# A change to a kernel

A Trainium2 kernel in raw Bass. Each change is traced through the code before it is run; then its result is given, and at the end why.

## The inputs

From the reference program:

~~~python
D_MODEL = 1024
BATCH = 1
SEQ = 256
DEPTH = 2
DEC_BATCH = 8
DEC_SEQ = 4
PAST_LEN = 256
PAGE_SIZE = 128
NSA_HEADS = 8
NSA_KV_HEADS = 2
NSA_GROUP = NSA_HEADS // NSA_KV_HEADS
HEAD_DIM = 64
NSA_WIDTH = NSA_HEADS * HEAD_DIM
KV_WIDTH = NSA_KV_HEADS * HEAD_DIM
CMP_BLOCK = 32
CMP_STRIDE = 16
CMP_HIDDEN = 128
SEL_BLOCK = 64
SEL_TOP_N = 16
SEL_FORCE = 1e4
WINDOW = 512
WIN_Q_BLOCK = 128
SEL_Q_BLOCK = 64
REL_BUCKETS = 32
REL_MAX_DIST = 128
M_HEADS = 4
M_HEAD_DIM = 128
M_WIDTH = M_HEADS * M_HEAD_DIM
CONV_W = 4
M_CHUNK = 64
D_FF = 2816
N_EXPERTS = 8
TOP_K = 2
MOE_BLOCK = 128
EPS = 1e-6
IN_WIDTHS = (NSA_WIDTH, KV_WIDTH, KV_WIDTH, KV_WIDTH, KV_WIDTH, KV_WIDTH, KV_WIDTH, 3 * NSA_HEADS, M_WIDTH, M_WIDTH, 2 * M_HEADS, D_MODEL, D_MODEL)
IN_COLS = NSA_WIDTH + 6 * KV_WIDTH + 3 * NSA_HEADS + 2 * M_WIDTH + 2 * M_HEADS + 2 * D_MODEL
kernel_name = 'nsa_mlstm_gated_hybrid_step'
~~~

The reference program's inputs, by name, type and shape:

~~~text
x_prompt: float32 [1, 256, 1024]
x_sample: float32 [8, 4, 1024]
cache_cmp_kv: float32 [2, 20, 128, 2, 2, 64]
cache_slc_kv: float32 [2, 20, 128, 2, 2, 64]
cache_win_kv: float32 [2, 8, 256, 2, 2, 64]
state_mlstm_C: float32 [2, 8, 4, 128, 128]
state_mlstm_n: float32 [2, 8, 4, 128]
state_mlstm_m: float32 [2, 8, 4]
state_mlstm_conv: float32 [2, 8, 3, 512]
page_table: int32 [8, 2]
rel_bias_table: float32 [32, 8]
norm_mix: float32 [2, 1024]
norm_ffn: float32 [2, 1024]
norm_final: float32 [1024]
w_in: float32 [2, 1024, 4384]
cmp_pe: float32 [2, 2, 32, 64]
cmp_w1: float32 [2, 2, 32, 64, 128]
cmp_w2: float32 [2, 2, 128, 64]
m_conv_w: float32 [2, 4, 512]
m_conv_b: float32 [2, 512]
m_qkv: float32 [2, 3, 4, 128, 128]
m_gate_bias: float32 [2, 2, 4]
m_norm: float32 [2, 512]
w_up_a: float32 [2, 512, 1024]
w_up_b: float32 [2, 512, 1024]
w_out: float32 [2, 1024, 1024]
ffn_w1: float32 [1, 1024, 2816]
ffn_w3: float32 [1, 1024, 2816]
ffn_w2: float32 [1, 2816, 1024]
moe_router: float32 [1, 1024, 8]
moe_w1: float32 [1, 8, 1024, 2816]
moe_w3: float32 [1, 8, 1024, 2816]
moe_w2: float32 [1, 8, 2816, 1024]
~~~

## The kernel

This version passes the check below. Parts that the changes do not touch are left out, as marked.

~~~python
from contextlib import ExitStack
import numpy as np
import concourse.bass as bass
from concourse import mybir
ALU = mybir.AluOpType
ACT = mybir.ActivationFunctionType
F32 = mybir.dt.float32
I32 = mybir.dt.int32
F32R = mybir.dt.float32r
AX = mybir.AxisListType
P = 128
D = 1024
KD = D // P
# ... lines 14 to 16 left out
N = T + NS
# ... lines 18 to 47 left out
def constants():
# ... lines 49 to 59 left out
    put("ones", np.ones((P, P)))
# ... lines 61 to 65 left out
    start = np.ones(N)
# ... lines 67 to 71 left out
    put("cvalid", np.stack([r >= 31, np.ones(P)], axis=1))
# ... lines 73 to 79 left out
    put("valid", np.stack([np.ones(P), np.ones(P), r < NS], axis=1))
# ... lines 81 to 121 left out
    def __init__(self, sem, per, first=0, n=None):
        self.sem, self.per, self.first, self.n = sem, per, first, per if n is None else n
    def at(self, l, k=None):
        return l * self.per + self.first + (self.n if k is None else k)
# ... lines 126 to 128 left out
def build(nc, a, outs):
    with ExitStack() as ctx:
# ... lines 131 to 140 left out
        def take(n, at=None):
# ... lines 142 to 153 left out
        hT = take(KD * N).rearrange("p (k n) -> p k n", k=KD)
# ... lines 155 to 182 left out
        xsq = take(KD * N, X_at + 2316).rearrange("p (k n) -> p k n", k=KD)
# ... lines 184 to 249 left out
        at = [RAW_AT]
# ... lines 251 to 264 left out
        at = [RAW_AT]
# ... lines 266 to 274 left out
        yg = [t.rearrange("p k n -> p (k n)")[:, 0:2 * D].rearrange("p (r c) -> p r c", r=2) for t in (hT, xT, hT)]
# ... lines 276 to 287 left out
        sq_out = [t.rearrange("p k n -> p (k n)")[:, 0:D] for t in (hT, xT)]
# ... lines 289 to 298 left out
        destf, gate2 = (rtake(6).rearrange("p (m r) -> p m r", m=3) for _ in range(2))
        nbB = rtake(P)
        gmx, gsum, fss, frs, rsd = (rtake(3) for _ in range(5))
        fsq = rtake(6).rearrange("p (m i) -> p m i", m=3)
        rel, gother = rtake(6), rtake(6)
        nbase, warm = rtake(1), rtake(1)
        Gl, Gr = (xin[:, i * 3 * P:(i + 1) * 3 * P].rearrange("p (m s) -> p m s", m=3) for i in range(2))
        GlT = rtake(N)
        cnt, nblk, estart, eend, nb2 = (rtake(1) for _ in range(5))
        ge1, ge2, Mw, off = (rtake(NITEM) for _ in range(4))
        desti = nc.alloc_sbuf_tensor_at("slots", [P, 6], I32, offset=BASE + 4 * TOT + 128)
        cvec = small[:, 0:2]
        nm = small[:, 2:6].rearrange("p (i r) -> p i r", i=2)
        sums = small[:, 6:10].rearrange("p (i r) -> p i r", i=2)
        gg = small[:, 10:14].rearrange("p (i r) -> p i r", i=2)
        cmx = small[:, 14:22]
        csm = small[:, 22:30]
        m0c = small[:, 30:38]
        snm = small[:, 38:41]
        ssm = small[:, 41:44]
        sgg = small[:, 44:47]
        dn = small[:, 48:51]
        dn2 = small[:, 52:55]
        dn3 = small[:, 56:59]
        mout = small[:, 60:69]
        warm_m = small[:, 69:70]
        gns = take(72).rearrange("p (m c) -> p m c", m=3)
        router = take(KD * NE).rearrange("p (k e) -> p k e", k=KD)
        ps = ctx.enter_context(nc.psum_tensor("ps", [P, 8, 512], F32))
        scr = nc.dram_tensor("bias_scratch", (H, WB), F32)
        gscr = nc.dram_tensor("gate_scratch", (2, NS, 24), F32)
        scr, gscr = scr.ap(), gscr.ap()
        xd = nc.dram_tensor("token_slots", (NITEM * P, D), F32).ap()
        def ev(name, per=1):
            return Event(ctx.enter_context(nc.semaphore(name)), per)
        wl = [ev(f"weights_in_{s}", 10) for s in range(3)]
        s_setup, w8_st, hank = ev("setup_in", 16 * 14).steps(80, 16, 128)
        s_xin = ev("x_in")
        y_st = ev("y_st", 16 * 3)
        pt_in, st_cmp = ev("pages_in"), ev("st_cmp", 16)
# ... lines 339 to 345 stand in the diff
        xg_ev, q_ev, kv_ev, u_ev, cst_ev, uc_d, if_ev, qz_ev = ev("mixer_vector", 26).steps(8, 4, 6, 4, 1, 1, 1, 1)
        cv_ev, gs_ev, o_ev, uc_a, ct_a, kt_ev, lf_a, lf_a2, row_a, hid_ev, kc_a = ev("mixer_scalar", 19).steps(
            1, 1, 4, 1, 5, 1, 1, 1, 1, 2, 1)
        lf_d, ct_d, lf_d2, row_d, c_ev, mqk_ev, hidr_ev, kc_d = ev("compress_vector", 19).steps(1, 4, 1, 1, 2, 8, 1, 1)
        cs_pe, cx_d, cx_a, cx_n, cx_t, pct_ev = (ev("cs_pe", 2), ev("cx_sub", 2), ev("cx_exp", 2), ev("cx_norm", 2),
                                                 ev("cx_tr", 2), ev("pct_ev", 2))
        s_pe, sa_ev, nm_ev, ex_ev, p_ev, t_pe, pt_ev, pv_pe, on_ev = (
            ev("scores_pe", 16), ev("scores_taken", 16), ev("rowmax", 16), ev("probs", 16), ev("probs_gated", 16),
            ev("probsT_pe", 16), ev("probsT_ev", 16), ev("pv_pe", 16), ev("on_ev", 2))
        sw_in = ev("past_in", 28 * 16)
        skt_pe, skt_a, skt_d = ev("skt_pe", 8), ev("skt_evA", 4), ev("skt_evD", 4)
        ss_pe, sadd, snm_ev, sex_ev, sps_ev, st_pe, spt_ev, spv_pe, son_ev = (
            ev("s_scores_pe", 2), ev("s_taken", 2), ev("s_max", 2), ev("s_probs", 2), ev("s_gated", 2),
            ev("s_probsT", 2), ev("s_probsT_ev", 2), ev("s_pv_pe", 2), ev("s_on_ev", 2))
        gsS_st, gsS_in = ev("sample_gates", 32).steps(16, 16)
        m0_in, c0_in, n0_in = ev("m0_in", 16), ev("c0_in", 16), ev("n0_in", 16)
        rt_pe, vt_pe = ev("mlstm_in_tensor", 7).steps(1, 6)
        rt_ev, wcb_ev, vt_ev = ev("mlstm_in_scalar", 5).steps(1, 1, 3)
        ktk_ev = ev("ktok_ev", 3)
        mz_ev = ev("mqz_ev")
        mb_pe, md_ev, me_ev, ma_ev, num_pe, mh_ev = (ev("mb_pe", 4), ev("md_ev", 4), ev("me_ev", 4), ev("ma_ev", 4),
                                                    ev("num_pe", 4), ev("mh_ev", 4))
        cp_pe, om_pe, no_pe = ev("mlstm_out_tensor", 6).steps(1, 4, 1)
        var2_ev, hn_ev, om_ev = ev("mlstm_out_vector", 9).steps(1, 4, 4)
        cp_ev, ms_ev, sd2_ev, no_ev = ev("mlstm_out_scalar", 4).steps(1, 1, 1, 1)
        cn_pe, cn_ev = ev("state_tensor", 4), ev("state_vector", 4)
        vz_ev, cs_ev = ev("vz_ev", 4), ev("c0_scaled", 4)
        gt_pe, gt_ev = ev("channel_gate_pe", 16), ev("channel_gate_ev", 16)
        fa_pe, f_pe, wo_pe = ev("merge_tensor", 24).steps(8, 8, 8)
        fa_ev, f_ev, wo_ev = ev("merge_vector", 24).steps(8, 8, 8)
        st_kv, st_state = ev("st_kv", 16 * 12), ev("st_state", 16 * 8)
        st_win = ev("st_win", 16)
        ff_pe, ff_a, ff_sil, ff_m, ff_h, ff_g = (ev("ff_pe", 22), ev("ff_scaled", 22), ev("ff_silu", 22), ev("ff_mult", 22), ev("ff_high", 22),
                                           ev("ff_low", 22))
        f_in = [ev(f"ffn_in_{i}") for i in range(NFRAW)]
        f_hi, f_lo, hh_ev, hl_ev = ev("ffn_unit_high", 34), ev("ffn_unit_low", 34), ev("rows_high_ev", KD), ev("rows_low_ev", KD)
        fy_pe, fy_ev = ev("fy_pe", 16), ev("fy_ev", 8)
        def fy_at(d):
            return fy_pe.at(0, 4 * (d // 2) + 3 + d % 2)
        def ffn_used(u):
            if u < 22:
                return ff_pe.sem, ff_pe.at(0, 2 * (u // 2) + 2)
            d, part = (u - 22) // 3, (u - 22) % 3
            return fy_pe.sem, fy_pe.at(0, 4 * d + (1, 2, 4)[part])
# ... lines 390 to 412 left out
        ident, ones, rev = c("ident"), c("ones"), c("rev")
# ... lines 414 to 441 left out
        def _(sp):
# ... lines 443 to 464 left out
            def mixer_chunk(l, j):
# ... lines 466 to 469 left out
                if j in cols:
# ... lines 471 to 475 left out
                    elif j == 4:
# ... lines 477 to 481 left out
                elif j == 5:
                    put(s, split(pslot(s, 32, P), a["cmp_w1"][l].rearrange("v (j p) e -> p (v j) e", p=P), (0, 11, 22, 32)))
                elif j == 6:
# ... lines 485 to 487 left out
            def half_chunk(l, name):
# ... lines 489 to 497 left out
                elif kind == "G":
# ... lines 499 to 511 left out
            for l in range(2):
# ... lines 513 to 528 left out
                if l == 0:
# ... lines 530 to 532 left out
                    for u in range(34):
# ... lines 534 to 536 left out
                        elif u == 3:
                            sp.wait_ge(wo_pe.sem, wo_pe.at(0, 4))
                        elif u >= NFRAW:
# ... lines 540 to 544 left out
                        else:
                            (d, part) = ((u - 22) // 3, (u - 22) % 3)
                            f0, f1 = FPART[part], FPART[part + 1]
# ... lines 548 to 575 left out
                    unit(0, "A", 0, 3, 3)
                    sp.wait_ge(st_kv.sem, st_kv.at(1))
                    sp.wait_ge(st_state.sem, st_state.at(1))
                    wf = a["vecs"][V_FFN + 8:V_FFN + 9, :]
                    sp.dma_start(wffn, bass.AP(wf.tensor, wf.offset, [[0, P], [1, D]])).then_inc(wf_in.sem, 16)
                    sp.wait_ge(wo_pe.sem, wo_pe.at(1, 4))
                    unit(0, "A", 0, 2, 2)
                    sp.wait_ge(wo_pe.sem, wo_pe.at(1, 6))
                    unit(0, "A", 1, 0, 4)
                    sp.wait_ge(wo_pe.sem, wo_pe.at(1, 8))
                    unit(0, "A", 1, 1, 5)
                    gf = a["vecs"][V_FIN:V_FIN + 1, :]
                    sp.dma_start(gfin, bass.AP(gf.tensor, gf.offset, [[0, P], [1, D]])).then_inc(gf_in.sem, 16)
                    sp.wait_ge(items.sem, items.at(0))
                    n1 = sp.value_load(itemi[0:1, NITEM + 1:NITEM + 2], min_val=1, max_val=NITEM - 1)
                    with sp.Fori(0, n1) as w:
                        e0 = sp.value_load(itemi[0:1, bass.ds(w, 1)], min_val=0, max_val=NE - 1)
                        e1 = sp.value_load(itemi[0:1, bass.ds(w + 1, 1)], min_val=0, max_val=NE - 1)
                        for i in range(NB_U):
                            u = i + AHEAD
                            kind, ch, j = BODY[u % NB_U]
                            sp.wait_ge(used.sem, NB_U * w + u + 7)
                            sp.sem_inc(asked.sem, 1)
                            unit(e1 if (kind, ch) == ("A", 0) or u >= NB_U else e0, kind, ch, j, (LEAD + u) % NRAW)
                    e0 = sp.value_load(itemi[0:1, bass.ds(n1, 1)], min_val=0, max_val=NE - 1)
                    for u in range(AHEAD, len(LAST)):
                        kind, ch, j = LAST[u]
                        sp.wait_ge(used.sem, NB_U * n1 + u + 7)
                        sp.sem_inc(asked.sem, 1)
                        unit(e0, kind, ch, j, (LEAD + u) % NRAW)
            for m in range(2):
                sp.wait_ge(fo_d.sem, fo_d.at(0, m + 1))
                sp.dma_start(outs["y_p"][0, m * P:m * P + P, :], xo[:, m, :]).then_inc(y_st.sem, 16)
            sp.wait_ge(fo_d.sem, fo_d.at(0, 3))
            sp.dma_start(outs["y_s"].rearrange("b t c -> (b t) c"), xo[0:NS, 2, :]).then_inc(y_st.sem, 16)
            sp.wait_ge(y_st.sem, y_st.at(0))
        @block.tensor
        def _(pe):
            def mm(out, lhsT, rhs, start=True, stop=True):
                return nc.tensor.matmul(out, lhsT, rhs, start=start, stop=stop)
# ... lines 616 to 628 stand in the diff
            m.then_inc(w8_pe.sem, 1)
            tr(ps[:, 2, 0:P], vrow[:, 0:P])
            tr(ps[:, 2, P:P + 24], vrow[0:24, P:2 * P]).then_inc(vt_pe0.sem, 1)
            pe.wait_ge(w8_ev.sem, w8_ev.at(0))
            rs = c("rowsel").rearrange("p (t r) -> p t r", t=TS)
            for t in range(TS):
                mm(ps[:, 3, 0:PAST], rs[0:H, t, :], w8[0:H, 3 - t:3 - t + PAST], t == 0, t == TS - 1)
            for t in range(TS):
                new = w8[0:H, DIM0 - t:DIM0 - t + TS]
                new = bass.AP(new.tensor, new.offset, [new.ap[0], [0, NB], [1, TS]])
                mm(ps[:, 3, PAST:N], rs[0:H, t, :], new, t == 0, t == TS - 1)
            for t in range(TS):
                m = mm(ps[:, 3, N:N + NC_BLK], rs[0:H, t, :], w8[0:H, 34 - t:34 - t + 16 * 14 + 1:16], t == 0, t == TS - 1)
            m.then_inc(bp1_pe.sem, 1)
            pe.wait_ge(s_xin.sem, s_xin.at(0, 80))
            for k in range(KD):
                if k >= 4:
                    pe.wait_ge(xt_ev.sem, xt_ev.at(0, k - 3))
                b = 4 + k % 4
                for m in range(3):
                    i = tr(ps[:, b, m * P:m * P + ROWS[m]], xtok[0:ROWS[m], m, k * P:k * P + P])
                i.then_inc(xt_pe.sem, 1)
            pe.wait_ge(hank.sem, hank.at(0))
            pe.wait_ge(xt_ev.sem, xt_ev.at(0, 8))
            for i in range(4):
                m = mm(ps[:, 4 + i, :], rev, Lh[:, 2 * i:2 * i + 2, 0:T])
            m.then_inc(bp1_pe.sem, 1)
            pe.wait_ge(bp_ev.sem, bp_ev.at(0, 1))
            for q in range(hq):
                m = mm(ps[:, 3, 256 * q:256 * q + 120], rev, Lh[:, :, 159 - P * q:159 - P * q + 225:16])
            m.then_inc(bp1_pe.sem, 1)
            for l in range(2):
                if l == 0:
                    pe.wait_ge(bp_ev.sem, bp_ev.at(0))
                    pe.wait_ge(vt_ev0.sem, vt_ev0.at(0))
                else:
                    pe.wait_ge(fy_ev.sem, fy_ev.at(0))
# ... lines 666 to 677 stand in the diff
                    m = tr(ps[:, 7, h * 24:h * 24 + 24], cvp[0:24, h * P:h * P + P])
                m.then_inc(cv_pe.sem, 1)
                for f in range(2):
                    pe.wait_ge(wl[(1 + f) % 3].sem, mixer_in(l, 1 + f))
                    w = pslot(1 + f, KD, KV_HALF)
                    for m in range(3):
                        b = (4 + 3 * f + m) % 8
                        if b < 2:
                            pe.wait_ge(q_ev.sem, q_ev.at(l, b + 1))
                        elif b == 7:
                            pe.wait_ge(cv_ev.sem, cv_ev.at(l))
                        for k in range(KD):
                            if f == 0 and m == 0:
                                pe.wait_ge(h_ev.sem, h_ev.at(2 * l, k + 1))
                            i = mm(ps[0:ROWS[m], b, 0:KV_HALF], hT[:, k, m * P:m * P + ROWS[m]], w[:, k, :], k == 0, k == KD - 1)
                        i.then_inc(kv_pe.sem, 1)
                pe.wait_ge(wl[0].sem, mixer_in(l, 3))
                w = pslot(0, KD, 512)
                for h in range(MH):
                    if h < 2:
                        pe.wait_ge(q_ev.sem, q_ev.at(l, 3 + h))
                    else:
                        pe.wait_ge(kv_ev.sem, kv_ev.at(l, h - 1))
                    for k in range(KD):
                        m = mm(ps[:, 2 + h, 0:N], w[:, k, h * P:h * P + P], hT[:, k, :], k == 0, k == KD - 1)
                    m.then_inc(u_pe.sem, 1)
                pe.wait_ge(wl[1].sem, mixer_in(l, 4))
                w = pslot(1, KD, 548)
                for h in range(MH):
                    pe.wait_ge(kv_ev.sem, kv_ev.at(l, 3 + h))
                    for k in range(KD):
                        m = mm(ps[:, (6 + h) % 8, 0:N], w[:, k, h * P:h * P + P], hT[:, k, :], k == 0, k == KD - 1)
                    m.then_inc(o_pe.sem, 1)
                pe.wait_ge(u_ev.sem, u_ev.at(l))
                for k in range(KD):
                    m = mm(ps[0:36, 2, 0:N], w[:, k, 512:548], hT[:, k, :], k == 0, k == KD - 1)
                m.then_inc(if_pe.sem, 1)
                pe.wait_ge(cmp_in.sem, cmp_in.at(l))
                for s in range(9):
                    if s >= 2:
# ... lines 718 to 763 left out
                def gate_tile(n, bank, part=None):
# ... lines 765 to 767 left out
                    if n >= 2 and part != 1:
                        pe.wait_ge(gt_ev.sem, gt_ev.at(l, n - 1))
                    for k in range(KD) if part is None else range(4 * part, 4 * part + 4):
                        m = mm(ps[:, bank, 0:N], w[:, k, (d % 2) * P:(d % 2) * P + P], hT[:, k, :], k == 0, k == KD - 1)
                    if part != 0:
# ... lines 773 to 854 left out
                def sample_values(t, bank, gate, gate_bank):
                    pe.wait_ge(spt_ev.sem, spt_ev.at(l, t + 1))
                    mm(ps[:, bank, 0:P], VcS[0:64, t, :], PTn[0:64, 2 * P:3 * P], True, False)
                    for b in range(4):
                        for r in range(2):
                            for g in range(2):
                                mm(ps[:, bank, 32 * b:32 * b + 32], swV[:, r, b, g, :], PTs[:, r, g, 32 * b:32 * b + 32],
                                   False, False)
                            gate_part(gate, gate_bank, 2 * b + r)
                    for r in range(2):
                        x = 384 + 256 * r
                        m = mm(ps[:, bank, 0:P], kv[0:NS, 2, x:x + P], PTn[0:NS, r * P:r * P + P], False, r == 1)
                    m.then_inc(spv_pe.sem, 1)
                def gate_part(n, bank, k):
# ... lines 869 to 873 left out
                    m = mm(ps[:, bank, 0:N], w[:, k, (d % 2) * P:(d % 2) * P + P], hT[:, k, :], k == 0, k == KD - 1)
# ... lines 875 to 931 left out
                def up_half(x, d, bank):
# ... lines 933 to 935 left out
                    for k in range(4):
                        m = mm(ps[:, bank, 0:N], w[:, 4 * x + k, (d % 2) * P:(d % 2) * P + P], src[:, k, :], k == 0, k == 3)
# ... lines 938 to 987 left out
                    if h == 3:
                        pe.wait_ge(fa_ev.sem, fa_ev.at(l, 7))
                    for m in range(3):
                        i = tr(ps[:, OM_BANK[h], m * P:m * P + ROWS[m]], hm[0:ROWS[m], m, h, :])
                    i.then_inc(om_pe.sem, 1)
                pe.wait_ge(fa_ev.sem, fa_ev.at(l))
                pe.wait_ge(om_ev.sem, om_ev.at(l))
                for d in range(8):
                    if d >= 2:
                        pe.wait_ge(f_ev.sem, f_ev.at(l, d - 1))
                    up_half(1, d, 5 - d % 2)
                    if d in (0, 2, 4):
                        state_update(1 + d // 2)
                    if d == 6:
                        pe.wait_ge(cn_ev.sem, cn_ev.at(l))
                        tr(ps[0:NS, 3, 0:P], C0[:, :, :, 128:129].rearrange("p b h e -> p (b h e)"))
                        tr(ps[0:MH, 3, P:2 * P], Cp[:, :, 128:129].rearrange("p h e -> p (h e)"))
                        for h in range(MH):
                            m = tr(ps[0:27, 6, h * P:h * P + P], cstage[:, h, :])
                        m.then_inc(no_pe.sem, 1)
                pe.wait_ge(f_ev.sem, f_ev.at(l))
                pe.wait_ge(no_ev.sem, no_ev.at(l))
                def by_tokens(k):
                    pe.wait_ge(wo_ev.sem, wo_ev.at(1, k + 1))
                    for m in range(3):
                        n = ROWS[m]
                        i = tr(ps[0:n, 2 + 2 * m + k // 4, (k % 4) * P:(k % 4) * P + P], xT[:, k, m * P:m * P + n])
                    if k % 4 == 3:
                        i.then_inc(xt2_pe.sem, 1)
                    i = mm(ps[64:72, 6, 0:N], router[:, k, :], xT[:, k, :], k == 0, k == KD - 1)
                    if k == KD - 1:
                        i.then_inc(lgt_pe.sem, 1)
                for d in range(8):
                    sem, at, w = in_of(f"W{d // 2}", l)
                    pe.wait_ge(sem, at)
                    if d >= 4 and l == 0:
                        pe.wait_ge(wo_ev.sem, wo_ev.at(l, d - 3))
                    if d >= 2 and l == 1:
                        pe.wait_ge(wo_ev.sem, wo_ev.at(l, d - 1))
                    b = d % 4 if l == 0 else d % 2
# ... lines 1028 to 1036 stand in the diff
                        mm(o, wh, xh, first, False)
                        mm(o, wh, xl, False, False)
                        return mm(o, wlo, xh, False, last)
                    for f in range(22):
                        b = 1 + 2 * (f % 3)
                        if f >= 3:
                            pe.wait_ge(ff_m.sem, ff_m.at(0, f - 2))
                        for x in range(2):
                            u = f - f % 2 + x
                            wh, wlo = (t.rearrange("p (k x) -> p k x", k=KD)[:, :, (f % 2) * P:(f % 2) * P + P]
                                       for t in (fhi[u % NFHI], flow[u % NFRAW]))
                            if f % 2 == 0:
                                pe.wait_ge(f_lo.sem, f_lo.at(0, u + 1))
                            if f < 2:
                                pe.wait_ge(wo_ev.sem, wo_ev.at(0, 6 + x if f == 0 else 8))
                            for k in range(KD):
                                if f == 0 and x == 0:
                                    pe.wait_ge(hl_ev.sem, hl_ev.at(0, k + 1))
# ... lines 1055 to 1061 stand in the diff
                            pe.wait_ge(fy_ev.sem, fy_ev.at(0, d - 2))
                        for part in range(3):
                            u = 22 + 3 * (d // 2) + part
                            f0, f1 = FPART[part], FPART[part + 1]
                            pe.wait_ge(f_lo.sem, f_lo.at(0, u + 1))
                            if d == 0:
                                pe.wait_ge(ff_g.sem, ff_g.at(0, f1))
                            for i in range(2):
                                wh, wlo = (t[:, 0:256 * (f1 - f0)].rearrange("p (f x) -> p f x", x=256)[:, :, i * P:i * P + P]
                                           for t in (fhi[u % NFHI], flow[u % NFRAW]))
                                for f in range(f0, f1):
                                    m = triple(ps[:, YBANK[(d + i) % 4], 0:N], wh[:, f - f0, :], wlo[:, f - f0, :],
# ... lines 1074 to 1081 stand in the diff
                    pe.sem_inc(used.sem, 8)
                    pe.wait_ge(lgt_d.sem, lgt_d.at(0))
                    for m in range(3):
                        i = nc.tensor.transpose(ps[0:ROWS[m], 0, 320 + 8 * m:328 + 8 * m], srow[64:72, m * P:m * P + ROWS[m]],
                                                ident[64:72, 64:72])
                    i.then_inc(lg_pe.sem, 1)
                    pe.wait_ge(xt2_ev.sem, xt2_ev.at(0))
                    pe.wait_ge(sel_d.sem, sel_d.at(0))
                    for m in range(3):
                        n = ROWS[m]
                        for j in range(m):
                            mm(ps[0:n, 6, 64 + 8 * m:72 + 8 * m], ones[:, 0:n], sel[:, j, :], j == 0, False)
                        mm(ps[0:n, 6, 64 + 8 * m:72 + 8 * m], c("tri")[0:n, 0:n], sel[0:n, m, :], m == 0, True)
                    for m in range(3):
                        i = mm(ps[0:NE, 6, 96:97], sel[0:ROWS[m], m, :], ones[0:ROWS[m], 0:1], m == 0, m == 2)
                    i.then_inc(pos_pe.sem, 1)
                    pe.wait_ge(x0_d.sem, x0_d.at(0))
                    for k in range(KD):
                        for m in range(3):
                            n = ROWS[m]
                            i = mm(ps[:, 4 + k // 4, (k % 4) * P:(k % 4) * P + P], h2[0:n, m, k * P:k * P + P], Sel0[0:n, m, :],
                                   m == 0, m == 2)
                    i.then_inc(x_pe.sem, 1)
                    pe.wait_ge(pos_d.sem, pos_d.at(0))
                    mm(ps[0:NE, 6, 100:101], c("etri")[0:NE, :], nblk[0:NE, :])
                    for m in range(3):
                        mm(ps[0:ROWS[m], 6, 104 + 8 * m:112 + 8 * m], nbB[0:NE, 0:ROWS[m]], c("etri")[0:NE, :])
                    mm(ps[:, 6, 148:149], nbB[0:NE, :], ones[0:NE, 0:1]).then_inc(nb_pe.sem, 1)
                    def turn_item():
                        for k in range(KD):
                            i = tr(ps[:, 4 + k // 4, (k % 4) * P:(k % 4) * P + P], xin[:, k * P:k * P + P])
                        i.then_inc(x_pe.sem, 1)
                    def product(o, xh, xl, wh, wlo, first, last):
                        mm(o, xh, wh, first, False)
                        mm(o, xh, wlo, False, False)
                        return mm(o, xl, wh, False, last)
                    def up(c, j, g):
                        n = 2 * CHW[c]
                        wh, wlo = (t[:, 0:2 * n].rearrange("p (k n) -> p k n", k=2) for t in (Wh[g % 3], Wl[g % NRAW]))
                        for i in range(2):
# ... lines 1122 to 1141 left out
                    def item(w, units):
                        turn_gated(w, 0)
                        for u, (kind, c, j) in enumerate(units):
# ... lines 1145 to 1148 left out
                            elif (kind, c, j) == ("C", 2, 0):
# ... lines 1150 to 1164 left out
                    for j in range(LEAD):
                        pe.wait_ge(lo.sem, j + 1)
                        up(0, j, j)
                        if j == 0:
                            pe.wait_ge(nb_d.sem, nb_d.at(0))
                            mm(ps[0:1, 6, 128:128 + NITEM], c("eidx")[0:NE, :], Mw[0:NE, :])
                            mm(ps[0:1, 6, 128 + NITEM:129 + NITEM], nblk[0:NE, :], ones[0:NE, 0:1]).then_inc(it_pe.sem, 1)
# ... lines 1172 to 1185 left out
        def _(act):
# ... lines 1187 to 1190 left out
            def norm(idx, done=None, k0=0):
                if done is None:
                    act.wait_ge(xt_ev.sem, xt_ev.at(0, 8))
                for k in range(k0, KD):
                    if done is not None:
                        act.wait_ge(done.sem, done.at(idx // 2 if idx % 2 else 0, k + 1))
                    fn(hT[:, k, :], xT[:, k, :], ACT.Square).then_inc(sq_ev.sem, 1)
                act.wait_ge(var_ev.sem, var_ev.at(idx))
                fn(srow, srow, ACT.Sqrt).then_inc(sd_ev.sem, 1)
                act.wait_ge(cv_pe.sem, cv_pe.at(idx // 2))
                copy(uext[:, :, T + 3:UE].rearrange("p h (b x) -> p h b x", b=NB)[:, :, :, 0:3],
                     ps[:, 7, 0:96].rearrange("p (h b x) -> p h b x", h=MH, b=NB)).then_inc(cv_ev.sem, 1)
# ... lines 1203 to 1207 left out
            for l in range(2):
                if l == 0:
                    fn(warm_m, c("eps"), ACT.Sqrt)
                norm(2 * l, fy_ev if l == 1 else None, 6 * l)
# ... lines 1212 to 1245 left out
                def gate_tanh(n, bank):
                    x, d = GATE_TILES[n]
                    act.wait_ge(gt_pe.sem, gt_pe.at(l, n + 1))
                    fn(gsig[d // 4][:, x, d % 4, :], ps[:, bank, 0:N], ACT.Tanh, scale=0.5).then_inc(gt_ev.sem, 1)
# ... lines 1250 to 1348 left out
                if l == 0:
# ... lines 1350 to 1358 left out
                    for k in range(KD):
                        act.wait_ge(h_ev.sem, h_ev.at(1, k + 1))
                        copy(hTh[k], hT[:, k, :]).then_inc(hh_ev.sem, 1)
                        act.wait_ge(wo_ev.sem, wo_ev.at(0, k + 1))
                        fn(xsq[:, k, :], xT[:, k, :], ACT.Square).then_inc(sq_ev.sem, 1)
# ... lines 1364 to 1367 left out
                    act.wait_ge(var_ev.sem, var_ev.at(1))
                    fn(srow, srow, ACT.Sqrt).then_inc(sd_ev.sem, 1)
# ... lines 1370 to 1381 left out
                    for u in range(26, 34):
# ... lines 1383 to 1385 left out
                        if u in (28, 31, 33):
                            for k in (2 * ((u - 26) // 3), 2 * ((u - 26) // 3) + 1):
                                act.wait_ge(fy_ev.sem, fy_ev.at(0, k + 1))
                                fn(hT[:, k, :], xT[:, k, :], ACT.Square).then_inc(sq_ev.sem, 1)
                else:
# ... lines 1391 to 1464 left out
                    def square_rows(i):
                        for m in range(3):
                            n = ROWS[m]
                            e = fn(hT.rearrange("p k n -> p (k n)")[0:n, 512 * m:512 * m + 512], ps[0:n, 2 + 2 * m + i, :],
# ... lines 1469 to 1485 left out
                    act.wait_ge(fsum_d.sem, fsum_d.at(0))
                    fn(rsd, rsd, ACT.Sqrt, scale=1.0 / D, bias=c("eps")).then_inc(rsd_a.sem, 1)
                    act.wait_ge(lgx_d.sem, lgx_d.at(0))
                    fn(gx[:, :, :], gx[:, :, :], ACT.Exp).then_inc(lgx_a.sem, 1)
                    item_high(0)
                    high_first(3)
                    act.wait_ge(items.sem, items.at(0))
                    n1 = act.value_load(itemi[0:1, NITEM + 1:NITEM + 2], min_val=1, max_val=NITEM - 1)
                    for u in range(2):
                        b = (LEAD + u) % NRAW
                        act.wait_ge(raw_in[b].sem, landed(BODY, u))
                        act.wait_ge(used.sem, u + 10)
                        copy(Wh[(LEAD + u) % 3], raw[b]).then_inc(hi.sem, 1)
                    act.wait_ge(used.sem, 12)
                    fn(sl[:, 0:CHW[0]], ab_ps[:, 0:CHW[0]], ACT.Silu).then_inc(m_sil.sem, 1)
                    act.wait_ge(raw_in[0].sem, landed(BODY, 2))
                    act.wait_ge(used.sem, 12)
                    copy(Wh[0], raw[0]).then_inc(hi.sem, 1)
                    with act.Fori(0, n1) as w:
                        item(w, BODY)
                    item(n1, LAST)
            def final_std(m):
                n = ROWS[m]
                act.wait_ge(fa_d.sem, fa_d.at(0, m + 1))
                fn(fss[0:n, m:m + 1], fss[0:n, m:m + 1], ACT.Sqrt, scale=1.0 / D, bias=c("eps")[0:n, :]).then_inc(fr_a.sem, 1)
            for m in range(3):
                n = ROWS[m]
                for i in range(2):
                    act.wait_ge(fx_d.sem, fx_d.at(0, 2 * m + i + 1))
                    fn(sq_out[m % 2][0:n, 512 * i:512 * i + 512], x2[0:n, m, 512 * i:512 * i + 512], ACT.Square,
                       accum_out=fsq[0:n, m, i:i + 1]).then_inc(fs_a.sem, 1)
                if m >= 1:
                    final_std(m - 1)
            final_std(2)
        @block.vector
        def _(dve):
            V = nc.vector
            def tt(out, x, y, op):
                return V.tensor_tensor(out, x, y, op)
            def bc(x, n):
# ... lines 1526 to 1532 stand in the diff
                V.reciprocal(srow, srow)
                dve.drain()
                for k in range(KD):
                    V.scalar_tensor_tensor(out=hT[:, k, :], in0=xT[:, k, :], scalar=vT[:, col + k:col + k + 1],
                                               in1=srow, op0=ALU.mult, op1=ALU.mult).then_inc(h_ev.sem, 1)
            dve.wait_ge(w8_pe.sem, w8_pe.at(0))
            for i in range(2):
                m = tt(w8[0:H, 272 * i:272 * i + 272], ps[0:H, i, 0:272], c("future")[0:H, 272 * i:272 * i + 272], ALU.add)
            m.then_inc(w8_ev.sem, 1)
            V.memset(ssum[:, :, :], 1.0)
            V.memset(R, 0.0)
            V.memset(Qz[:, :, :], 0.0)
            dve.wait_ge(bp1_pe.sem, bp1_pe.at(0))
            own = c("own").rearrange("p (m x) -> p m x", m=2)
            for t in range(2):
                V.tensor_copy(biasS[:, t, 0:PAST], ps[:, 3, 0:PAST])
                tt(biasS[:, t, PAST:N], ps[:, 3, PAST:N], own[:, t, :], ALU.add)
            V.tensor_copy(biasSc, ps[:, 3, N:N + NC_BLK]).then_inc(bp_ev.sem, 1)
            dve.wait_ge(bp2_pe.sem, bp2_pe.at(0))
            V.tensor_copy(biasP[:, :, :].rearrange("p (i h) x -> p i (h x)", i=4), ps[:, 4:8, :]).then_inc(bp_ev.sem, 1)
            dve.wait_ge(bp3_pe.sem, bp3_pe.at(0))
            for q in range(2):
                m = V.tensor_copy(biasC[:, q, :, :], ps[:, 3, 256 * q:256 * q + 120].rearrange("p (h n) -> p h n", h=H))
            m.then_inc(bp_ev.sem, 1)
            dve.wait_ge(s_xin.sem, s_xin.at(0, 80))
            dve.wait_ge(vt_ev0.sem, vt_ev0.at(0))
            tt(router[:, :, :], router[:, :, :], rep(vT[:, V_FFN + 8:V_FFN + 16], NE), ALU.mult)
            def rows_weighted(l, k):
                V.tensor_scalar(xg[:, k, :], xT[:, k, :], vT[:, V_MIX + 8 * l + k:V_MIX + 8 * l + k + 1], None, ALU.mult
                                ).then_inc(xg_ev.sem, 1)
            for l in range(2):
                dve.wait_ge(vt_ev0.sem, vt_ev0.at(0))
                if l == 0:
                    for k in range(KD):
                        dve.wait_ge(xt_ev.sem, xt_ev.at(0, k + 1))
                        rows_weighted(0, k)
                norm(2 * l, V_MIX + 8 * l)
                for g in range(G):
                    dve.wait_ge(q_pe.sem, q_pe.at(l, g + 1))
                    V.scalar_tensor_tensor(out=qT[:, g, :], in0=ps[:, g, 0:N], scalar=HD ** -0.5, in1=srow,
# ... lines 1573 to 1837 left out
                    tt(hm[0:NS, 2, h, :], hm[0:NS, 2, h, :], bc(ssi[0:NS, 2, h:h + 1], MD), ALU.mult).then_inc(hn_ev.sem, 1)
                gate_a(6)
                gate_a(7)
                dve.wait_ge(o_ev.sem, o_ev.at(l))
                for h in range(MH):
                    dve.wait_ge(om_pe.sem, om_pe.at(l, h + 1))
                    V.scalar_tensor_tensor(out=omT[:, h, :], in0=ps[:, OM_BANK[h], 0:N],
                                           scalar=vT[:, V_MN + 4 * l + h:V_MN + 4 * l + h + 1],
                                           in1=oT[:, h, :], op0=ALU.mult, op1=ALU.mult).then_inc(om_ev.sem, 1)
                state_added(0)
                for d in range(8):
                    dve.wait_ge(f_pe.sem, f_pe.at(l, d + 1))
                    x = gsig[d // 4][:, :, d % 4, :]
                    V.scalar_tensor_tensor(out=x[:, 1, :], in0=x[:, 1, :], scalar=1.0, in1=ps[:, 5 - d % 2, 0:N],
                                           op0=ALU.add, op1=ALU.mult)
                    dve.drain()
                    tt(merged[:, d, :], x[:, 0, :], x[:, 1, :], ALU.add).then_inc(f_ev.sem, 1)
                    if d in (0, 2, 4):
                        state_added(1 + d // 2)
                def lowest(g, n):
                    tt(Wl[g % NRAW][:, 0:n], raw[g % NRAW][:, 0:n], Wh[g % 3][:, 0:n].bitcast(F32), ALU.subtract
                       ).then_inc(lo.sem, 1)
                def unit_low(u):
                    dve.wait_ge(f_hi.sem, f_hi.at(0, u + 1))
                    n = FU if u < 22 else 256 * (FPART[(u - 22) % 3 + 1] - FPART[(u - 22) % 3])
                    tt(flow[u % NFRAW][:, 0:n], fraw[u % NFRAW][:, 0:n], fhi[u % NFHI][:, 0:n].bitcast(F32), ALU.subtract
                       ).then_inc(f_lo.sem, 1)
                def rows_low(k):
                    dve.wait_ge(hh_ev.sem, hh_ev.at(0, k + 1))
                    tt(hTl[k], hT[:, k, :], hTh[k].bitcast(F32), ALU.subtract).then_inc(hl_ev.sem, 1)
                if l == 0:
                    dve.wait_ge(st_kv.sem, st_kv.at(0))
                for d in range(8):
                    dve.wait_ge(wo_pe.sem, wo_pe.at(l, d + 1))
                    b = d % 4 if l == 0 else d % 2
                    V.scalar_tensor_tensor(out=xT[:, d, :], in0=ps[:, b, 0:N], scalar=0.5, in1=xT[:, d, :],
                                           op0=ALU.mult, op1=ALU.add).then_inc(wo_ev.sem, 1)
                    if l == 0:
                        dve.drain()
                        V.tensor_scalar(hT[:, d, :], xT[:, d, :], vT[:, V_FFN + d:V_FFN + d + 1], None, ALU.mult
# ... lines 1878 to 1883 stand in the diff
                        dve.wait_ge(hi.sem, d // 2 - 1)
                        lowest(d // 2 - 2, UW)
# ... lines 1886 to 1891 stand in the diff
                    V.reciprocal(srow, srow)
                    dve.wait_ge(st_state.sem, st_state.at(0))
                    dve.drain()
                    unit_low(2)
                    unit_low(3)
                    for f in range(24):
                        if 1 <= f < 23:
                            t = f - 1
                            b = 1 + 2 * (t % 3)
                            dve.wait_ge(ff_pe.sem, ff_pe.at(0, f))
                            if t >= 2:
                                dve.wait_ge(ff_m.sem, ff_m.at(0, t - 1))
                                dve.wait_ge(ff_g.sem, ff_g.at(0, t - 1))
                            tt(sil[:, t % 2, :], ps[:, b, 0:N], srow, ALU.mult).then_inc(ff_a.sem, 1)
                            tt(gf[:, t % 2, :], ps[:, b + 1, 0:N], srow, ALU.mult)
                            dve.wait_ge(ff_sil.sem, ff_sil.at(0, f))
                            dve.drain()
                            tt(gf[:, t % 2, :], gf[:, t % 2, :], sil[:, t % 2, :], ALU.mult).then_inc(ff_m.sem, 1)
                        if f >= 2:
                            dve.wait_ge(ff_h.sem, ff_h.at(0, f - 1))
                            tt(fgl[:, f - 2, :], gf[:, f % 2, :], fgh[:, f - 2, :].bitcast(F32), ALU.subtract).then_inc(ff_g.sem, 1)
                        if f % 2 == 0 and 2 <= f:
                            unit_low(f + 2)
                            unit_low(f + 3)
                    for u in range(26, 34):
                        unit_low(u)
                        if u in (27, 30, 33):
                            for d in (2 * ((u - 27) // 3), 2 * ((u - 27) // 3) + 1):
                                dve.wait_ge(fy_pe.sem, fy_at(d))
                                tt(xT[:, d, :], xT[:, d, :], ps[:, YBANK[d % 4], 0:N], ALU.add).then_inc(fy_ev.sem, 1)
                                dve.drain()
                                rows_weighted(1, d)
                    for d in (6, 7):
                        dve.wait_ge(fy_pe.sem, fy_at(d))
                        tt(xT[:, d, :], xT[:, d, :], ps[:, YBANK[d % 4], 0:N], ALU.add).then_inc(fy_ev.sem, 1)
                        dve.drain()
                        rows_weighted(1, d)
                else:
                    dve.wait_ge(st_state.sem, st_state.at(1))
                    dve.wait_ge(st_kv.sem, st_kv.at(1))
# ... lines 1932 to 1997 left out
                    V.tensor_scalar(nbB[0:NE, :], ones[0:NE, :], nblk[0:NE, :], None, ALU.mult).then_inc(pos_d.sem, 1)
# ... lines 1999 to 2341 left out
~~~

## The check

Each version is built for the chip and then run in the instruction-level simulator with its race detector on. The run must end, and the outputs must be finite and agree with the reference within bounds. A version can fail by a data race, a semaphore race, a deadlock, NaN or inf, wrong values, a read of memory that it has not written, or a refusal by the build. The simulator fills memory that was never written with NaN and refuses most reads of bytes that still belong to an earlier tile.

## Change 1, to the kernel above

~~~diff
--- before.py
+++ after.py
@@ -339,7 +339,7 @@
         w8_pe, vt_pe0, bp1_pe, xt_pe, bp2_pe, bp3_pe = ev("setup_tensor", 13).steps(1, 1, 1, 8, 1, 1)
         w8_ev, bp_ev = ev("setup_vector", 4).steps(1, 3)
         vt_ev0, xt_ev = ev("setup_scalar", 9).steps(1, 8)
-        sq_ev, ss_pe0, var_ev, sd_ev, h_ev = ev("sq_done", KD), ev("sumsq_pe"), ev("var_done"), ev("std_done"), ev("h_done", KD)
+        sq_ev, sqsum_ev, ss_pe0, var_ev, sd_ev, h_ev = ev("sq_done", KD), ev("sq_summed"), ev("sumsq_pe"), ev("var_done"), ev("std_done"), ev("h_done", KD)
         cvp_in, cmp_in = ev("conv_in", 16), ev("cmp_in", 16 * 34)
         q_pe, cv_pe, kv_pe, u_pe, o_pe, if_pe, ct_pe, kt_pe, hid_pe, mqk_pe, kc_pe = ev("mixer_tensor", 41).steps(
             4, 1, 6, 4, 4, 1, 9, 1, 2, 8, 1)
@@ -616,13 +616,10 @@
             def tr(out, x):
                 k = x.shape[0]
                 return nc.tensor.transpose(out, x, ident[0:k, 0:k])
-            def norm(idx, k0, k1):
+            def norm(idx):
                 bank, squares = (7, xsq) if idx == 1 else (4, hT)
-                for k in range(k0, k1):
-                    pe.wait_ge(sq_ev.sem, sq_ev.at(idx, k + 1))
-                    i = mm(ps[:, bank, 0:N], ones, squares[:, k, :], k == 0, k == KD - 1)
-                if k1 == KD:
-                    i.then_inc(ss_pe0.sem, 1)
+                pe.wait_ge(sqsum_ev.sem, sqsum_ev.at(idx))
+                mm(ps[:, bank, 0:N], ones, squares[:, 0, :]).then_inc(ss_pe0.sem, 1)
             pe.wait_ge(s_setup.sem, s_setup.at(0))
             for i in range(2):
                 m = mm(ps[0:H, i, 0:272], tab[0:NBUCKET, :], c("bucket")[0:NBUCKET, 272 * i:272 * i + 272])
@@ -666,12 +663,12 @@
                 pe.wait_ge(wl[0].sem, mixer_in(l, 0))
                 w = pslot(0, KD, 512)
                 for g in range(G):
-                    if g == 1:
-                        norm(2 * l, 0 if l == 0 else KD - 2, KD)
                     for k in range(KD):
                         if g == 0:
                             pe.wait_ge(xg_ev.sem, xg_ev.at(l, k + 1))
                         m = mm(ps[:, g, 0:N], w[:, k, g * P:g * P + P], xg[:, k, :], k == 0, k == KD - 1)
+                        if g == 1 and k == 3:
+                            norm(2 * l)
                     m.then_inc(q_pe.sem, 1)
                 pe.wait_ge(cvp_in.sem, cvp_in.at(l))
                 for h in range(MH):
@@ -1028,9 +1025,7 @@
                     for k in range(KD):
                         m = mm(ps[:, b, 0:N], w[:, k, (d % 2) * P:(d % 2) * P + P], merged[:, k, :], k == 0, k == KD - 1)
                     m.then_inc(wo_pe.sem, 1)
-                    if d >= 2 and l == 0:
-                        norm(1, d - 2, d - 1)
-                    elif d >= 2:
+                    if d >= 2 and l == 1:
                         by_tokens(d - 2)
                 if l == 0:
                     def triple(o, wh, wlo, xh, xl, first, last):
@@ -1055,7 +1050,7 @@
                                 m = triple(ps[:, b + x, 0:N], wh[:, k, :], wlo[:, k, :], hTh[k], hTl[k],
                                            k == 0, k == KD - 1)
                             if f == 0 and x == 0:
-                                norm(1, KD - 2, KD)
+                                norm(1)
                         m.then_inc(ff_pe.sem, 1)
                     for d in range(0, 8, 2):
                         if d >= 4:
@@ -1074,8 +1069,6 @@
                                                fgh[:, f, :], fgl[:, f, :], f == 0, f == 21)
                                 if i == 1 or part == 2:
                                     m.then_inc(fy_pe.sem, 1)
-                            if d >= 2 and part < 2:
-                                norm(2, d - 2 + part, d - 1 + part)
                 else:
                     by_tokens(KD - 2)
                     by_tokens(KD - 1)
@@ -1526,7 +1519,19 @@
                 return bass.AP(x.tensor, x.offset, list(x.ap[:-1]) + [[0, n]]) if x.ap[-1][1] == 1 else x
             def rep(x, n):
                 return bass.AP(x.tensor, x.offset, list(x.ap) + [[0, n]])
+            def squares_paired(idx, sq, k):
+                dve.wait_ge(sq_ev.sem, sq_ev.at(idx, k + 2))
+                tt(sq[:, k, :], sq[:, k, :], sq[:, k + 1, :], ALU.add)
+            def squares_summed(idx, sq):
+                dve.drain()
+                tt(sq[:, 0, :], sq[:, 0, :], sq[:, 2, :], ALU.add)
+                tt(sq[:, 4, :], sq[:, 4, :], sq[:, 6, :], ALU.add)
+                dve.drain()
+                tt(sq[:, 0, :], sq[:, 0, :], sq[:, 4, :], ALU.add).then_inc(sqsum_ev.sem, 1)
             def norm(idx, col):
+                for k in range(0, KD, 2):
+                    squares_paired(idx, hT, k)
+                squares_summed(idx, hT)
                 dve.wait_ge(ss_pe0.sem, ss_pe0.at(idx))
                 V.tensor_scalar(srow, ps[:, 4, 0:N], 1.0 / D, EPS, ALU.mult, ALU.add).then_inc(var_ev.sem, 1)
                 dve.wait_ge(sd_ev.sem, sd_ev.at(idx))
@@ -1878,6 +1883,8 @@
                                         ).then_inc(h_ev.sem, 1)
                         if d >= 1:
                             rows_low(d - 1)
+                        if d in (2, 4, 6):
+                            squares_paired(1, xsq, d - 2)
                         if d in (5, 6):
                             unit_low(d - 5)
                     if l == 1 and d in (4, 6):
@@ -1886,6 +1893,8 @@
                 dve.drain()
                 if l == 0:
                     rows_low(KD - 1)
+                    squares_paired(1, xsq, 6)
+                    squares_summed(1, xsq)
                     dve.wait_ge(ss_pe0.sem, ss_pe0.at(1))
                     V.tensor_scalar(srow, ps[:, 7, 0:N], 1.0 / D, EPS, ALU.mult, ALU.add).then_inc(var_ev.sem, 1)
                     dve.wait_ge(sd_ev.sem, sd_ev.at(1))
~~~

### Trace

1. Hunks, in order.
 - Events: a new event `sqsum_ev` ("sq_summed", per 1).
 - PE `norm(idx)`: eight accumulating matmuls over `squares[:, k, :]` become one matmul of `squares[:, 0, :]`, in bank 7 (idx 1) or bank 4, after `sqsum_ev`.
 - Mixer q loop: `norm(2 * l)` moves from before g=1 into g=1 after k=3.
 - Output-projection loop: `norm(1, d - 2, d - 1)` goes; `by_tokens` stays for l=1.
 - FFN f=0, x=0: `norm(1, KD - 2, KD)` becomes `norm(1)`.
 - FFN second half: the `norm(2, ...)` pieces go.
 - DVE: `squares_paired` and `squares_summed` are added and called in DVE `norm`, in the d loop (d = 2, 4, 6, on `xsq`) and after `rows_low(KD - 1)`.

2. Are the removed pieces all accounted for? Old idx 0 covered k 0..7 in one call. Old idx 1 covered k = 0..5 at d = 2..7, then 6 and 7. Old idx 2 covered k = 0..5 at d = 2, 4, 6 with part 0 and 1, then 6 and 7. That makes 8 each time, so no further call with three arguments can be hiding in the omitted lines.

3. Arithmetic of the tree. Pairs give sq0=0+1, sq2=2+3, sq4=4+5, sq6=6+7. Then sq0+=sq2, sq4+=sq6, then sq0+=sq4. Slot 0 holds all eight. The matmul with `ones` sums over partitions, with default start=True and stop=True, so it overwrites its bank. DVE then scales by 1/D as before. The value is the same up to fp32 rounding.

4. Same-engine order on DVE. The Trainium skill states on its VectorE page that consecutive DVE ops do not make a read-after-write safe by themselves. The four pair adds touch disjoint slots. `squares_summed` opens with `dve.drain()`, the two middle adds are disjoint, and a second `dve.drain()` precedes the last add, whose own completion raises `sqsum_ev`. Every dependent pair has a drain between.

5. Semaphore values. `at(l) = l * per + first + n`, so `sqsum_ev.at(idx)` is 1, 2, 3 for idx 0, 1, 2. DVE increments once per idx, and its next increment lies behind `dve.wait_ge(ss_pe0.sem, ss_pe0.at(idx))`, which PE raises only after its own wait. One incrementer, one waiter; an early increment cannot satisfy a wrong wait. `sq_ev.at(idx, k + 2)` gives 2, 4, 6, 8 for idx 0, 10..16 for idx 1 and 18..24 for idx 2. ACT raises eight per idx, and its next round depends on later DVE work, so that also holds.

6. Deadlock for idx 0? PE g=0 waits `xg_ev.at(0, 8)`, which DVE raises in `rows_weighted` before its `norm`. ACT squares after `xt_ev` 8. DVE pairs, sums, increments; PE reaches g=1, k=3 and runs the matmul. DVE waits `q_pe` only after `norm`. There is no cycle.

7. Deadlock for idx 1? At d=2, DVE waits `sq_ev.at(1, 2)`, the square of k=1. ACT does it after `h_ev.at(1, 2)` and `wo_ev.at(0, 2)`, both raised by DVE at d=1. Just before, `rows_low(1)` already waited for `hh_ev` 2, and the printed ACT loop issues that square next, needing only `wo_ev` 2. At d=6 it needs the square of k=5: `h_ev` 6 and `wo_ev` 6, both raised at d=5. After the loop, `sq_ev` 16 needs `h_ev.at(1, 8)`, raised at d=7. The omitted lines 1364 to 1367 may sit inside this ACT loop; the final `rows_low(7)` already required ACT to get as far as the copy of k=7, and the square of 7 follows directly. The new waits ask nothing further of ACT.

8. PE side of idx 1: at f=0, x=0 it needs `f_lo` 1 (`unit_low(0)` at d=5) and `hl_ev` 1..8, all before `squares_summed`. DVE waits for `ss_pe0` only after its increment. The order closes.

9. Deadlock for idx 2? ACT squares k 0..5 in the l=0 tail after `fy_ev`, and 6, 7 at the l=1 start (`norm(2, fy_ev, 6)`). DVE raises all of `fy_ev` and `xg_ev` for l=1 before its l=1 norm. PE starts l=1 after `fy_ev.at(0)`. PE no longer has to stop in the fy loop for squares, which removes waits only.

10. Did the removed PE waits protect anything else? In the l=0 projection loop banks 0..3 rotate, guarded from d=4 by `wo_ev.at(l, d - 3)`; bank 3's earlier transpose is guarded by `no_ev`. The FFN's first writes to banks 1 and 2 wait `wo_ev` 6 and 7, covering d=5 and d=6. `hTh` and `hTl` are covered by `hl_ev`. In the fy loop the `fy_ev`, `f_lo` and `ff_g` waits stay.

11. PSUM banks. Bank 7 for idx 1: FFN f uses 1..6 and the projection 0..3, so bank 7 is free there. Bank 4 for idx 0: its bias reader is behind `bp_ev.at(0)`. For idx 2, bank 4's FFN readings on DVE precede `fy_ev` 8. The norm matmul sits inside the open group of bank 1, a different bank, and the skill's PSUM page limits a `first_mm` clear to the bank written. Variable `m` still names the bank 1 matmul when `m.then_inc(q_pe.sem, 1)` runs, since `norm` has its own scope. The next writer of bank 4, kv f=0, m=0, waits `h_ev.at(2 * l, k + 1)`, after the DVE read.

12. Lifetimes of the squares. The even slots now live longer: PE read `xsq[:, 0..5]` during the projection before, DVE reads slots 0, 2 and 4 again in `squares_summed` after the loop now. Could a load overwrite them? The printed unit u=3 waits `wo_pe.at(0, 4)`, and where `fraw` lies is left out. Slots 6 and 7 already stayed until f=0, x=0, and u >= `NFRAW` waits on `ffn_used`, whose first value `ff_pe` 2 comes after PE's norm. DVE's `sil`/`gf` writes come after `squares_summed` on its own stream. The printed lines show no overwriter. `hT` for idx 2 is likewise kept until its own normalised rows are written.

13. Those rows overwrite `hT` after `ss_pe0`, so PE's read of slot 0 is finished, and ACT's writes were seen through `sq_ev`. DVE's own adds lie behind drains.

14. Operand legality: three SBUF operands, all on partitions 0..127, in-place with exact overlap. `hT` is subtracted without a bitcast in `rows_low`, beside `hTh[k].bitcast(F32)`, so it is plain fp32; `xsq` comes from the same `take`. All N columns are written by ACT first. One more semaphore is added; the total cannot be formed.

15. No step found a fault. The riskiest new access is DVE's in-place add on `xsq` and `hT` beside ACT's squares and PE's read; `dve.wait_ge(sq_ev.sem, sq_ev.at(idx, k + 2))` and `pe.wait_ge(sqsum_ev.sem, sqsum_ev.at(idx))` close it. What remains is the unprinted placement of `xsq` against early loads. The forecast is that the version passes.

Verdict before the run: it passes the check (chance of passing: 88 in 100).

### Result

The version passed the check. It also gave the right result on a Trainium2 chip.

## Why change 1 passed

A near version deadlocked:

~~~text
DeadlockException: Deadlock detected!
simulate(): machine quiescent with 55 timeline(s) still parked — deadlock:
  core 0 I-10193: parked on SemWait { wait: SyncWait { sync_type: semaphore, id: 195, ant_name: Some("fy_pe"), wait_mode: sem_ge_imm, wait_value: Some(16), wait_reg: None }, receive_overhead_ns: 8 }
  core 0 I-2061: parked on SemWait { wait: SyncWait { sync_type: semaphore, id: 175, ant_name: Some("merge_vector"), wait_mode: sem_ge_imm, wait_value: Some(41), wait_reg: None }, receive_overhead_ns: 29 }
[cut]
~~~

From that version to this one:

~~~diff
--- before.py
+++ after.py
@@ -1026,5 +1026,5 @@
                         m = mm(ps[:, b, 0:N], w[:, k, (d % 2) * P:(d % 2) * P + P], merged[:, k, :], k == 0, k == KD - 1)
                     m.then_inc(wo_pe.sem, 1)
-                    if d >= 2:
+                    if d >= 2 and l == 1:
                         by_tokens(d - 2)
                 if l == 0:
@@ -1530,5 +1530,5 @@
                 tt(sq[:, 0, :], sq[:, 0, :], sq[:, 4, :], ALU.add).then_inc(sqsum_ev.sem, 1)
             def norm(idx, col):
-                for k in range(0 if idx == 0 else 6, KD, 2):
+                for k in range(0, KD, 2):
                     squares_paired(idx, hT, k)
                 squares_summed(idx, hT)
~~~

The easiest break was in the output-projection loop, which runs for both layers. Change 1 drops the l=0 branch there, so the other branch needs its own layer test: `if d >= 2 and l == 1:`. `by_tokens(k)` begins with `pe.wait_ge(wo_ev.sem, wo_ev.at(1, k + 1))`, fixed to layer 1. `wo_ev` is the third step of `ev("merge_vector", 24).steps(8, 8, 8)`, so for k=0 the value is 24 + 16 + 1 = 41.

The near version had `if d >= 2:`. Its other difference, `range(0 if idx == 0 else 6, KD, 2)` in DVE `norm`, only leaves out waits at idx 2, so it cannot cause this deadlock; it would have left squares 1, 3 and 5 out of that sum. At l=0, d=2 PE waited for 41, while layer 0 raises that semaphore to at most 24. The message shows this: `merge_vector`, `Some(41)`. The increments above 24 come in layer 1, which PE cannot reach. The `fy_pe` wait for 16 is likely downstream: PE issues the second FFN product only after this loop.

The new waits are satisfiable too. At d = 2, 4, 6 DVE asks for `sq_ev` 10, 12, 14, squares whose inputs it has already produced. The drains order the dependent adds, and `sqsum_ev` releases PE. The rule follows from the code's own semaphore arithmetic; the message confirms it. The chip result was reported separately from the simulator pass.

The trace in hindsight. The forecast was right. Steps 4 to 9 decided it: the drains between dependent adds, `sqsum_ev` 1, 2, 3, `sq_ev` 2 to 8, 10 to 16 and 18 to 24, and the three deadlock checks, all of which recount correctly. The trace has a gap: step 1 notes that `by_tokens` stays for l=1, but no step computes its wait of 41 or asks what the new `l == 1` test prevents. Step 12 leaned on the unprinted placement of `fraw` and `xsq`, step 11 on the unprinted `YBANK` and earlier users of bank 7, and step 7 on omitted lines of the ACT loop. The pass settles these doubts for the checked run.

To carry over. When an if/elif inside a loop over layers loses its first branch, check that the remaining branch still excludes the other layer, and compute any hard-coded layer wait in it against what can be raised by then.
